# Moving the first pair's weight sums and the last token difference from VectorE to GpSimd, and normalising the last two token tiles one at a time

A Trainium2 kernel in raw Bass, reviewed for correctness before it was run.

## The reference

~~~python
import math
import jax
import jax.numpy as jnp
from jax import lax
import numpy as np
D_MODEL = 2048
BATCH = 1
SEQ = 512
DEPTH = 1
HEAD_DIM = D_MODEL // 16
N_HEADS_MOBA = 6
N_HEADS_FOX = 6
N_HEADS_MEM = 4
W_MOBA = N_HEADS_MOBA * HEAD_DIM
W_FOX = N_HEADS_FOX * HEAD_DIM
W_MEM = N_HEADS_MEM * HEAD_DIM
MIX_WIDTH = W_MOBA + W_FOX + W_MEM
IN_WIDTH = 4 * W_MOBA + 4 * W_FOX + N_HEADS_FOX + 2 * W_MEM
N_MEM = 256
MOBA_BLOCK = 256
MOBA_TOPK = 3
MOBA_Q_CHUNK = 16
FOX_Q_BLOCK = 128
T5_BUCKETS = 32
T5_MAX_DIST = 128
EPS = 1e-6
NEG = -1e30
kernel_name = "hybrid_moba_fox_memory_parallel_heads"
def rms_norm(x, g):
    xf = x.astype(jnp.float32)
    y = xf * lax.rsqrt(jnp.mean(xf * xf, axis=-1, keepdims=True) + EPS)
    return (y * g.astype(jnp.float32)).astype(x.dtype)
def split_heads(t, n_heads):
    b, s, _ = t.shape
    return t.reshape(b, s, n_heads, HEAD_DIM).transpose(0, 2, 1, 3)
def merge_heads(t):
    b, h, s, d = t.shape
    return t.transpose(0, 2, 1, 3).reshape(b, s, h * d)
def t5_bucket(dist):
    n = jnp.maximum(dist, 0)
    max_exact = T5_BUCKETS // 2
    nf = jnp.maximum(n, 1).astype(jnp.float32)
    large = max_exact + (jnp.log(nf / max_exact) / math.log(T5_MAX_DIST / max_exact)
                         * (T5_BUCKETS - max_exact)).astype(jnp.int32)
    large = jnp.minimum(large, T5_BUCKETS - 1)
    return jnp.where(n < max_exact, n, large)
def in_splits():
    sizes = [W_MOBA] * 4 + [W_FOX] * 4 + [N_HEADS_FOX] + [W_MEM] * 2
    return [int(v) for v in np.cumsum(sizes)[:-1]]
def moba_attention(q, k, v, rel_bias):
    b, h, s, dh = q.shape
    nb = -(-s // MOBA_BLOCK)
    pad = nb * MOBA_BLOCK - s
    k_blk = jnp.pad(k, ((0, 0), (0, 0), (0, pad), (0, 0))).reshape(b, h, nb, MOBA_BLOCK, dh)
    v_blk = jnp.pad(v, ((0, 0), (0, 0), (0, pad), (0, 0))).reshape(b, h, nb, MOBA_BLOCK, dh)
    k_mean = jnp.mean(k_blk.astype(jnp.float32), axis=3)
    scale = dh ** -0.5
    kk = max(min(MOBA_TOPK, nb - 1), 1)
    q_blk_id = jnp.arange(s) // MOBA_BLOCK
    gate = jnp.einsum('bhsd,bhnd->bhsn', q, k_mean.astype(q.dtype),
                      preferred_element_type=jnp.float32)
    past = jnp.arange(nb)[None, :] < q_blk_id[:, None]
    gate = jnp.where(past, gate, NEG)
    _, sel = lax.top_k(gate, kk)
    sel_valid = sel < q_blk_id[:, None]
    n_chunks = s // MOBA_Q_CHUNK
    q_c = q.reshape(b, h, n_chunks, MOBA_Q_CHUNK, dh).transpose(2, 0, 1, 3, 4)
    sel_c = sel.reshape(b, h, n_chunks, MOBA_Q_CHUNK, kk).transpose(2, 0, 1, 3, 4)
    val_c = sel_valid.reshape(b, h, n_chunks, MOBA_Q_CHUNK, kk).transpose(2, 0, 1, 3, 4)
    starts = jnp.arange(n_chunks, dtype=jnp.int32) * MOBA_Q_CHUNK
    b_idx = jnp.arange(b)[:, None, None, None]
    h_idx = jnp.arange(h)[None, :, None, None]
    h_idx5 = h_idx[..., None]
    blk_off = jnp.arange(MOBA_BLOCK)
    def chunk_fn(args):
        qc, selc, validc, start = args
        tq = start + jnp.arange(MOBA_Q_CHUNK)
        own = start // MOBA_BLOCK
        k_own = lax.dynamic_index_in_dim(k_blk, own, axis=2, keepdims=False)
        v_own = lax.dynamic_index_in_dim(v_blk, own, axis=2, keepdims=False)
        dist_own = tq[:, None] - (own * MOBA_BLOCK + blk_off)[None, :]
        l_own = jnp.einsum('bhqd,bhkd->bhqk', qc, k_own,
                           preferred_element_type=jnp.float32) * scale
        l_own = l_own + rel_bias[:, t5_bucket(dist_own)]
        l_own = jnp.where(dist_own >= 0, l_own, NEG)
        k_sel = k_blk[b_idx, h_idx, selc]
        v_sel = v_blk[b_idx, h_idx, selc]
        l_sel = jnp.einsum('bhqd,bhqnkd->bhqnk', qc, k_sel,
                           preferred_element_type=jnp.float32) * scale
        dist_sel = tq[None, None, :, None, None] - (selc[..., None] * MOBA_BLOCK + blk_off)
        l_sel = l_sel + rel_bias[h_idx5, t5_bucket(dist_sel)]
        l_sel = jnp.where(validc[..., None], l_sel, NEG)
        l_sel = l_sel.reshape(b, h, MOBA_Q_CHUNK, kk * MOBA_BLOCK)
        p = jax.nn.softmax(jnp.concatenate([l_sel, l_own], axis=-1), axis=-1).astype(v.dtype)
        out = jnp.einsum('bhqm,bhqmd->bhqd', p[..., :kk * MOBA_BLOCK],
                         v_sel.reshape(b, h, MOBA_Q_CHUNK, kk * MOBA_BLOCK, dh))
        out = out + jnp.einsum('bhqk,bhkd->bhqd', p[..., kk * MOBA_BLOCK:], v_own)
        return out.astype(q.dtype)
    out = lax.map(chunk_fn, (q_c, sel_c, val_c, starts))
    return out.transpose(1, 2, 0, 3, 4).reshape(b, h, s, dh)
def forgetting_attention(q, k, v, log_f):
    b, h, s, dh = q.shape
    c = jnp.cumsum(log_f, axis=-1)
    n_blk = s // FOX_Q_BLOCK
    q_c = q.reshape(b, h, n_blk, FOX_Q_BLOCK, dh).transpose(2, 0, 1, 3, 4)
    c_c = c.reshape(b, h, n_blk, FOX_Q_BLOCK).transpose(2, 0, 1, 3)
    starts = jnp.arange(n_blk, dtype=jnp.int32) * FOX_Q_BLOCK
    kpos = jnp.arange(s)
    scale = dh ** -0.5
    def blk_fn(args):
        qb, cb, start = args
        tq = start + jnp.arange(FOX_Q_BLOCK)
        l = jnp.einsum('bhqd,bhkd->bhqk', qb, k, preferred_element_type=jnp.float32) * scale
        l = l + cb[..., None] - c[:, :, None, :]
        l = jnp.where(kpos[None, :] <= tq[:, None], l, NEG)
        p = jax.nn.softmax(l, axis=-1).astype(v.dtype)
        return jnp.einsum('bhqk,bhkd->bhqd', p, v)
    out = lax.map(blk_fn, (q_c, c_c, starts))
    return out.transpose(1, 2, 0, 3, 4).reshape(b, h, s, dh)
def memory_attention(q, k, v):
    l = jnp.einsum('bhqd,bhmd->bhqm', q, k, preferred_element_type=jnp.float32) * (HEAD_DIM ** -0.5)
    p = jax.nn.softmax(l, axis=-1).astype(v.dtype)
    return jnp.einsum('bhqm,bhmd->bhqd', p, v)
def setup_inputs(seed: int = 0) -> dict:
    key = jax.random.key(seed)
    ks = jax.random.split(key, 11)
    f32 = jnp.float32
    x = jax.random.normal(ks[0], (BATCH, SEQ, D_MODEL), f32)
    mem = jax.random.normal(ks[1], (BATCH, N_MEM, D_MODEL), f32)
    w_in = jax.random.normal(ks[2], (DEPTH, D_MODEL, IN_WIDTH), f32) * D_MODEL ** -0.5
    b_forget = 2.0 + 0.5 * jax.random.normal(ks[3], (DEPTH, N_HEADS_FOX), f32)
    w_mem_kv = jax.random.normal(ks[4], (DEPTH, D_MODEL, 2 * W_MEM), f32) * D_MODEL ** -0.5
    w_out = jax.random.normal(ks[5], (DEPTH, MIX_WIDTH, D_MODEL), f32) * MIX_WIDTH ** -0.5
    g_pre = 1.0 + 0.1 * jax.random.normal(ks[6], (DEPTH, D_MODEL), f32)
    g_post = 1.0 + 0.1 * jax.random.normal(ks[7], (DEPTH, D_MODEL), f32)
    g_mem = 1.0 + 0.1 * jax.random.normal(ks[8], (DEPTH, D_MODEL), f32)
    rel_bias = 0.5 * jax.random.normal(ks[9], (N_HEADS_MOBA, T5_BUCKETS), f32)
    return {"x": x, "mem": mem, "w_in": w_in, "b_forget": b_forget, "w_mem_kv": w_mem_kv,
            "w_out": w_out, "g_pre": g_pre, "g_post": g_post, "g_mem": g_mem,
            "rel_bias": rel_bias}
def reference(x, mem, w_in, b_forget, w_mem_kv, w_out, g_pre, g_post, g_mem, rel_bias):
    for layer in range(DEPTH):
        h = rms_norm(x, g_pre[layer])
        proj = jnp.einsum('bsd,de->bse', h, w_in[layer])
        qa, ka, va, ga, qb, kb, vb, gb, fb, qm, gm = jnp.split(proj, in_splits(), axis=-1)
        out_a = moba_attention(split_heads(qa, N_HEADS_MOBA), split_heads(ka, N_HEADS_MOBA),
                               split_heads(va, N_HEADS_MOBA), rel_bias)
        log_f = jax.nn.log_sigmoid((fb + b_forget[layer]).astype(jnp.float32)).transpose(0, 2, 1)
        out_b = forgetting_attention(split_heads(qb, N_HEADS_FOX), split_heads(kb, N_HEADS_FOX),
                                     split_heads(vb, N_HEADS_FOX), log_f)
        mkv = jnp.einsum('bmd,de->bme', rms_norm(mem, g_mem[layer]), w_mem_kv[layer])
        km, vm = jnp.split(mkv, 2, axis=-1)
        out_m = memory_attention(split_heads(qm, N_HEADS_MEM), split_heads(km, N_HEADS_MEM),
                                 split_heads(vm, N_HEADS_MEM))
        y = jnp.concatenate([merge_heads(out_a) * jax.nn.silu(ga),
                             merge_heads(out_b) * jax.nn.silu(gb),
                             merge_heads(out_m) * jax.nn.silu(gm)], axis=-1)
        o = jnp.einsum('bse,ed->bsd', y, w_out[layer])
        x = x + rms_norm(o, g_post[layer])
    return x
_drawn_inputs = setup_inputs
def setup_inputs(seed=0):
    import zlib
    import numpy as np
    out = dict(_drawn_inputs(seed))
    spreads = {}
    factors = {'g_mem': 2.897}
    for name, (base, spread) in spreads.items():
        noise = np.random.default_rng([zlib.crc32(name.encode()), seed]).standard_normal(out[name].shape)
        drawn = base * np.exp(spread * noise) if base else spread * noise
        out[name] = jnp.asarray(drawn.astype(out[name].dtype))
    for name, factor in factors.items():
        out[name] = (out[name] * factor).astype(out[name].dtype)
    return out
~~~

## The kernel before

This version passed the check below.

Parts that the change does not touch are left out, as marked.

~~~python
import math
from contextlib import ExitStack
import numpy as np
import concourse.bass as bass
from concourse import mybir
F32 = mybir.dt.float32
F32R = mybir.dt.float32r
BF16 = mybir.dt.bfloat16
ALU = mybir.AluOpType
ACTF = mybir.ActivationFunctionType
AX_X = mybir.AxisListType.X
P = 128
D = 2048
S = 512
T2 = S // 2
KT = D // P
KH = KT // 2
QB = S // P
NMEM = 256
MB = NMEM // P
DH = 128
NA, NB, NM = 6, 6, 4
NAB = NA + NB
NH = NAB + NM
WG = NA * DH
SCALE = DH ** -0.5
EPS = 1e-6
NEG = -1e30
BIG = 3e38
BUCKETS, MAX_DIST = 32, 128
TABLE = 640
COL_F = 8 * WG
COL_QM = COL_F + NB
COL_GM = COL_QM + NM * DH
PW = KH * P
RAW = 6
RING = 3
OUT_RING = 5
SUMS = 3
STRIPS_MEM = 2 * NM
MEM_PIECES = 2 * STRIPS_MEM
PAIRS = NM + 2 * NAB
PRODUCTS = 7
OPERANDS = MEM_PIECES + PRODUCTS * PAIRS
PIECES = MEM_PIECES + 4 * PAIRS
OCH = D // 512
OUT_GROUPS = OCH // 2
SUBS = KH // 2
TILES = MB + QB
LAST_TILE = NAB - 1 - KH
TOK_A, TOK_B, TOK_C, TOK_D, TOK_E, TOK_F, TOK_G = range(7)
R11, R21, R22, R12 = range(4)
WHOLE = {TOK_A: 0, TOK_D: 1, TOK_F: 2}
LATE = {TOK_B: 0, TOK_C: 1, TOK_E: 2, TOK_G: 3}
Y_PART = {TOK_A: (0, 0), TOK_B: (0, 0), TOK_D: (1, 0), TOK_E: (0, 1), TOK_F: (1, 1), TOK_G: (1, 0)}
Y_ORDER = [TOK_A, TOK_D, TOK_B, TOK_C, TOK_E, TOK_G, TOK_F]
LATE_ORDER = [TOK_B, TOK_C, TOK_E, TOK_G]
PIECE_OF = {TOK_A: R11, TOK_D: R12, TOK_G: R22}
SUM_OF = {TOK_B: 0, TOK_C: 1, TOK_E: 2, TOK_F: 3}
SUM_USER = [TOK_B, TOK_C, TOK_E, TOK_F]
DRAM_SUM = {TOK_B: ((1, 0), (1, 1)), TOK_C: (None, (0, 0)), TOK_E: ((0, 0), (1, 0)), TOK_F: (None, (0, 1))}
CHAINED = {TOK_C: TOK_B, TOK_F: TOK_C}
SUM_QUARTERS = [(g, i, j) for i in (TOK_B, TOK_E, TOK_C, TOK_F) for g in (0, 1) for j in range(4)]
LOAD_AFTER = {5: 2, 6: 3, 7: 4, 9: 5}
TURN_AFTER = {3: (1, 0), 4: (1, 1), 5: (2, 0)}
TURNS = 4 * (TILES - MB)
ROOTS = 4
WARM_UP = 12
KEEP_WARM = 4
BETWEEN_HALVES = 10
SERIES = [1.0 / (2 * k + 1) for k in range(8, 0, -1)]
LOW_AT = [P * i * (i + 1) // 2 for i in range(QB - 1)]
MASK_PARTS = QB + QB - 2
def quarters_of(p):
    return [n for n in range(len(SUM_QUARTERS)) if 2 + 3 * n // 4 == p]
def operand(p, i):
    return MEM_PIECES + PRODUCTS * p + i
def piece(p, j):
    return MEM_PIECES + 4 * p + j
OUT_PRODUCTS = [(0, TOK_A), (0, TOK_D), (1, TOK_A)] + [
    (g, i) for g in range(OUT_GROUPS) for i in (TOK_B, TOK_C, TOK_E, TOK_F) + ((TOK_D,) if g else ()) + (TOK_G,)]
STEPS = [(g, i, j) for g, i in OUT_PRODUCTS for j in ((0, 2, 3, 1) if (g, i) == (0, TOK_D) else range(SUBS))]
STEP_OF = {step: n for n, step in enumerate(STEPS)}
OUT_PART = {TOK_A: (0, 0), TOK_D: (0, 1), TOK_G: (1, 1)}
LAST_STEPS = len(STEPS) - SUBS
X_AFTER = (LAST_STEPS - 5, LAST_STEPS - 1)
FINISH_DURING = {LAST_STEPS - SUBS + 1: (0, 2), LAST_STEPS - SUBS + 2: (1, 3)}
# ... lines 88 to 128 left out
def build(nc, x, mem, w_in, b_forget, w_mem_kv, w_out, g_pre, g_post, g_mem, rel_bias, buckets, out):
    ctx = ExitStack()
    with ctx:
        base = [(nc.sbuf_base + 31) // 32 * 32]
        def place(name, shape, dt, at=None):
            off = base[0] if at is None else at
            t = nc.alloc_sbuf_tensor_at(name, shape, dt, offset=off)
# ... lines 136 to 196 left out
        def token_operand(i):
            both = both_parts(i)
            return both[:, :, 0], both[:, :, 1]
        def token_f32(i):
            return parts_f32[:, LATE[i], :, 1] if i in LATE else whole_f32[:, WHOLE[i], :, 1]
        def mem_tile(part, kt):
# ... lines 203 to 212 left out
        def pb(name):
            return ctx.enter_context(nc.psum_tensor(name, [P, S], F32))
# ... lines 215 to 227 left out
        table_dram = nc.dram_tensor("table_dram", [NA, TABLE], F32).ap()
        toep_dram = nc.dram_tensor("toep_dram", [NA * P, S], F32).ap()
        negc_dram = nc.dram_tensor("negc_dram", [NB, S], F32).ap()
        y_dram = nc.dram_tensor("y_dram", [NH * P, S], F32).ap()
        sum_dram = {(g, i): nc.dram_tensor(f"sum_dram{g}{i}", [KH * P, S], F32).ap()
                    for g in range(OUT_GROUPS) for i in SUM_OF}
        y_dram_v = y_dram.rearrange("(e p) s -> p e s", p=P)
        def sem(name):
            return ctx.enter_context(nc.semaphore(name))
# ... lines 237 to 345 left out
        def turn_ps(pair, b):
            return mem_ps[b] if pair == 0 else tile_ps[b % 4]
        def raw_tile(m):
            return raw[:, m % RAW]
        def sum_tile(p, s):
            return sums[:, (4 * p + s) % SUMS]
        def first_taken(engine, p, half):
# ... lines 353 to 390 left out
        def _(sp):
            def load_tile(t):
                if t == 4:
                    sp.wait_ge(bank_turned, 8)
                    sp.wait_ge(squares_done, 1)
                if t == 5:
                    sp.wait_ge(mem_squared, 1)
                sp.dma_start(stage[:, t % 4], token_tile(t)).then_inc(stage_landed[t - MB], 16)
            def load_memory(half):
                cols = slice(D // 2 * half, D // 2 * (half + 1))
                for i in range(MB):
                    sp.dma_start(stage[:, i, cols], token_tile(i)[:, cols]).then_inc(mem_landed[i][half], 16)
            def load(m, src):
                before = m - RAW
                if before >= PIECES:
                    sp.wait_ge(lo_done, out_operand(STEPS[before - PIECES]) + 1)
                elif before >= MEM_PIECES:
                    p, j = divmod(before - MEM_PIECES, 4)
                    if j == R22:
                        sp.wait_ge(lo_done, operand(p, TOK_G) + 1)
                    else:
                        sp.wait_ge(sum_done, 4 * p + (4 if j == R12 else 3))
                elif before >= 0:
                    sp.wait_ge(lo_done, before + 1)
                sp.dma_start(raw_tile(m).rearrange("p (k n) -> p k n", n=src.shape[-1]), src
                             ).then_inc(raw_landed[m % RAW], 16)
            for t in range(STRIPS_MEM):
                for half in range(2):
                    if t == 0:
                        load_memory(half)
                    load(2 * t + half, w_kv_v[:, KH * half:KH * (half + 1), P * t:P * (t + 1)])
                    if 2 * t + half in LOAD_AFTER:
                        load_tile(LOAD_AFTER[2 * t + half])
                if t == 4:
                    sp.dma_start(relT[0:BUCKETS], rel_bias.rearrange("h b -> b h"),
                                 allow_slow_non_contiguous=True).then_inc(rel_landed, 16)
                    sp.dma_start(hot[:], buckets).then_inc(rel_landed, 16)
                    sp.dma_start(bfor[:], b_forget.rearrange("a h -> h a"),
# ... lines 429 to 486 left out
            def load_y(i):
                k, t = Y_PART[i]
                sp.wait_ge(used, operand(last_pair, i) + 1)
                for e0, e1 in ((0, LAST_TILE), (LAST_TILE + 1, KH)) if k else ((0, KH),):
                    sp.dma_start(token_f32(i)[:, e0:e1], y_dram_v[:, KH * k + e0:KH * k + e1, T2 * t:T2 * (t + 1)]
# ... lines 492 to 510 left out
            load_steps(X_AFTER[0], X_AFTER[1])
            sp.wait_ge(used, product_end(1, TOK_C))
            load_x(0)
            load_x(1)
# ... lines 515 to 522 left out
        def _(pe):
# ... lines 524 to 529 left out
            def strip(t, between):
                if t >= 3:
                    pe.wait_ge(mem_free, t - 2 if t < 5 else t - 1)
                for half in range(2):
                    pe.wait_ge(lo_done, 2 * t + half + 1)
                    w = weights(2 * t + half)
                    for k in range(KH):
# ... lines 537 to 544 left out
            def product(p, i):
# ... lines 546 to 565 left out
                if packed(p):
                    pe.wait_ge(hi_done, operand(p, i) + 1)
                    for k in range(KH):
                        pe.matmul(bank[:], w[:, 0, k], both[:, k], start=i in (TOK_A, TOK_B) and k == 0, stop=False,
                                  skip_group_check=True)
                pe.wait_ge(lo_done, operand(p, i) + 1)
                for k in range(KH):
                    if packed(p):
# ... lines 574 to 579 left out
            def turn_tiles(pair, half):
                for b in range(4 * half, 4 * half + 4):
                    n = 8 * pair + b
                    if b % 4 == 0:
                        for i in range(2):
                            if pair == 0:
                                pe.wait_ge(mem_landed[i][half], 16)
                            else:
                                pe.wait_ge(tile_scaled, 2 * (pair - 1) + i + 1)
                    if pair == 0 and b == 7:
                        pe.wait_ge(bank_taken, 1)
                    if n >= 12:
                        pe.wait_ge(bank_f32, n - 11)
                    for j in range(2):
                        kt = 2 * b + j
                        for i in range(2):
                            last = pe.transpose(turn_ps(pair, b)[:, 2 * P * j + P * i:2 * P * j + P * (i + 1)],
                                                stage[:, (2 * pair + i) % 4, P * kt:P * (kt + 1)], ident[:])
                    last.then_inc(bank_turned, 1)
            def turn_v_mem(m):
                pe.wait_ge(mem_free, NM + m + 1)
# ... lines 601 to 844 left out
        def _(act):
# ... lines 846 to 863 left out
            def hi_out(step):
                g, i, j = step
                n = out_operand(step)
                m = out_piece(step)
                act.wait_ge(raw_landed[m % RAW], 16 * (m // RAW + 1))
                at = STEP_OF[step]
                if at < RING:
                    act.wait_ge(used, n - RING + 1)
                elif at < OUT_RING:
                    act.wait_ge(lo_done, operand(last_pair, TOK_F) + 1)
                else:
                    act.wait_ge(used, n - OUT_RING + 1)
                hi(n, out_slot(step)[:, 0], raw_tile(m))
            def squares(t):
                if t >= MB:
                    act.wait_ge(stage_landed[t - MB], 16)
                    act.wait_ge(squares_done, t - 1)
                act.activation(waste[:], stage[:, t % 4], ACTF.Square, accum_out=sq[:, t:t + 1]
                               ).then_inc(squares_done, 1)
            def root(count, col, n=1, source=squares_done):
                act.wait_ge(source, count)
                act.activation(stat[:, 1, col:col + n], sq[:, col:col + n], ACTF.Sqrt, scale=1.0 / D, bias=eps[:]
                               ).then_inc(root_done, 1)
            def hi_memory(b0, b1):
                for b in range(b0, b1):
                    act.wait_ge(bank_turned, b + 1)
                    for j in range(2):
                        kt = 2 * b + j
# ... lines 892 to 894 left out
            def take_tokens(pair, half):
                dst = token_f32({(1, 0): TOK_B, (1, 1): TOK_G, (2, 0): TOK_E, (2, 1): TOK_F}[pair, half])
                for b in range(4 * half, 4 * half + 4):
                    act.wait_ge(bank_turned, 8 * pair + b + 1)
                    for j in range(2):
                        kt = 2 * b + j
# ... lines 901 to 908 left out
            def hi_late(i):
                if i == TOK_B:
                    act.wait_ge(used, MEM_PIECES)
                    act.wait_ge(parts_made, 1)
                if i in (TOK_C, TOK_E):
                    act.wait_ge(parts_made, 5)
                if i == TOK_G:
                    act.wait_ge(late_f32, 1)
                act.activation(late[:, LATE[i], :, 0], token_f32(i), ACTF.Copy).then_inc(late_hi, 1)
            def take_product(p, i):
                if i in (TOK_A, TOK_B, TOK_C):
                    act.wait_ge(used, operand(p, i) + 1)
                cols = slice(0, S if packed(p) else T2)
                parts = slice(0, 2 if packed(p) else 1)
# ... lines 923 to 941 left out
            def low_half(p, i):
                act.wait_ge(used, operand(p, i) + 1)
                if i == TOK_D:
                    act.wait_ge(e_less_six, p + 1)
# ... lines 946 to 949 left out
            def first_strip(p, i):
# ... lines 951 to 956 left out
                else:
                    act.wait_ge(used, operand(p, i) + 1)
                head = MHead(p) if p < NM else ABHead((p - NM) // 2)
                if half == 0:
                    act.wait_ge(scores_done, head.scores)
                act.activation(q[:, 0, cols], bank[:, 0:T2], ACTF.Copy, scale=SCALE).then_inc(q_hi, 1)
            def second_strip(p, i):
# ... lines 964 to 968 left out
                else:
                    if packed(p):
                        act.wait_ge(merged, merge_count(p, TOK_G))
                    else:
                        act.wait_ge(used, operand(p, i) + 1)
                    src = d_ps[p % 2][:, 0:T2]
                if p >= NM and (p - NM) % 2 == 0:
# ... lines 976 to 1034 left out
            for half in range(2):
                act.wait_ge(mem_landed[0][half], 16)
            squares(0)
            hi_mem(4)
            hi_mem(5)
            act.wait_ge(mem_squared, 1)
            root(1, 0, MB)
            squares(2)
            root(2, 2)
            hi_mem(6)
            squares(3)
            root(3, 3)
            hi_mem(7)
            hi_keys(0)
            squares(4)
            hi_mem(8)
            hi_keys(1)
            hi_mem(9)
            hi_keys(2)
            take_tokens(1, 0)
            hi_mem(10)
            squares(5)
            root(5, 4, 2)
            hi_mem(11)
            hi_keys(3)
            take_tokens(1, 1)
            hi_mem(12)
            hi_mem(13)
            for i, (bank, lo_, hi_) in enumerate(table_banks):
                act.wait_ge(table_made, i + 1)
                act.activation(table[:, lo_:hi_], bank[0:NA, 0:hi_ - lo_], ACTF.Copy).then_inc(table_copied, 1)
            take_tokens(2, 0)
            hi_mem(14)
            act.wait_ge(forget_landed, 32)
            act.wait_ge(wf_cleared, 2)
            act.activation(wf[:, 0, :, 0:NB], wf_raw[:, 0:KH], ACTF.Copy, scale=-1.0)
            act.activation(wf[:, 1, :, 0:NB], wf_raw[:, KH:KT], ACTF.Copy)
            act.activation(wf[:, 2, :, 0:NB], wf_raw[:, 0:KH], ACTF.Copy)
# ... lines 1073 to 1144 left out
            for p in range(PAIRS):
                for i in range(PRODUCTS):
# ... lines 1147 to 1152 left out
                    if p == last_pair and i == TOK_E:
                        act.wait_ge(y_landed[TOK_A], 16)
                        hi_y(TOK_A)
                    after_operand(p, i)
# ... lines 1157 to 1240 left out
        def _(dve):
            steps = [0]
            def chain(ins):
                steps[0] += 1
                ins.then_inc(stat_step, 1)
                dve.wait_ge(stat_step, steps[0])
            def minus(dst, a_, hi_):
                return dve.tensor_tensor(dst, a_, hi_.bitcast(F32), ALU.subtract)
            def lo_mem(n):
                dve.wait_ge(hi_done, n + 1)
                minus(ring[:, n % RING, 1], raw_tile(n), ring[:, n % RING, 0]).then_inc(lo_done, 1)
            def add_weights(p, i):
                if i not in SUM_OF:
                    return
                s = SUM_OF[i]
                for j in {0: (R21, R22), 1: (R11,), 2: (R11, R21), 3: (R12,)}[s]:
                    m = piece(p, j)
                    dve.wait_ge(raw_landed[m % RAW], 16 * (m // RAW + 1))
                before = 4 * p + s - SUMS
                if before >= 0:
                    dve.wait_ge(lo_done, operand(before // 4, SUM_USER[before % 4]) + 1)
                if s == 1:
                    dve.wait_ge(sum_done, 4 * p + 1)
                elif s == 3:
                    dve.wait_ge(sum_done, 4 * p + 2)
                elif s == 0 and p > 0:
                    dve.wait_ge(sum_done, 4 * p)
                one, two = {0: (raw_tile(piece(p, R21)), raw_tile(piece(p, R22))),
                            1: (sum_tile(p, 0), raw_tile(piece(p, R11))),
                            2: (raw_tile(piece(p, R11)), raw_tile(piece(p, R21))),
                            3: (sum_tile(p, 1), raw_tile(piece(p, R12)))}[s]
                dve.tensor_tensor(sum_tile(p, s), one, two, ALU.add).then_inc(sum_done, 1)
            def lo_operand(p, i):
                n = operand(p, i)
                dve.wait_ge(hi_done, n + 1)
                src = sum_tile(p, SUM_OF[i]) if i in SUM_OF else raw_tile(piece(p, PIECE_OF[i]))
                minus(ring[:, n % RING, 1], src, ring[:, n % RING, 0]).then_inc(lo_done, 1)
            def lo_out(step):
                dve.wait_ge(hi_done, out_operand(step) + 1)
                slot = out_slot(step)
                minus(slot[:, 1], raw_tile(out_piece(step)), slot[:, 0]).then_inc(lo_done, 1)
            def rstd(count, col, meanwhile=lambda: None, n=1):
                c = slice(col, col + n)
                dve.tensor_scalar(stat[:, 0, c], sq[:, c], 1.0 / D, EPS, ALU.mult, ALU.add)
                meanwhile()
                dve.wait_ge(root_done, count)
                chain(dve.reciprocal(stat[:, 2, c], stat[:, 1, c]))
                if n == 1:
                    chain(dve.scalar_tensor_tensor(out=stat[:, 3, c], in0=stat[:, 2, c], scalar=stat[:, 2, c],
                                                   in1=stat[:, 0, c], op0=ALU.mult, op1=ALU.mult))
                else:
                    chain(dve.tensor_tensor(stat[:, 3, c], stat[:, 2, c], stat[:, 2, c], ALU.mult))
                    chain(dve.tensor_tensor(stat[:, 3, c], stat[:, 3, c], stat[:, 0, c], ALU.mult))
                chain(dve.tensor_scalar(stat[:, 3, c], stat[:, 3, c], -0.5, 1.5, ALU.mult, ALU.add))
                chain(dve.tensor_tensor(stat[:, 4, c], stat[:, 2, c], stat[:, 3, c], ALU.mult))
            def scale_tiles(root_count, t, n=1):
                dve.wait_ge(squares_done, t + n - 1)
                rstd(root_count, t, n=n)
                for i in range(t, t + n):
                    one = stage[:, i % 4]
                    dve.tensor_scalar(one, one, stat[:, 4, i:i + 1], None, ALU.mult).then_inc(tile_scaled, 1)
            def lo_memory(b0, b1):
                for b in range(b0, b1):
                    dve.wait_ge(bank_hi, b + 1)
                    for j in range(2):
                        kt = 2 * b + j
                        last = dve.scalar_tensor_tensor(
                            out=mem_tile(1, kt), in0=turn_ps(0, b)[:, T2 * j:T2 * (j + 1)],
                            scalar=gains[:, 0, kt:kt + 1], in1=mem_tile(0, kt).bitcast(F32),
                            op0=ALU.mult, op1=ALU.subtract)
                    last.then_inc(bank_taken, 1)
            def lo_whole(i):
                dve.wait_ge(whole_hi, WHOLE[i] + 1)
                if i == TOK_F:
                    dve.wait_ge(parts_made, 5)
                high, low = tok[:, WHOLE[i], :, 0], tok[:, WHOLE[i], :, 1]
                if i == TOK_A:
                    last = dve.scalar_tensor_tensor(out=low, in0=token_f32(TOK_B), scalar=-1.0, in1=high.bitcast(F32),
                                                    op0=ALU.mult, op1=ALU.subtract)
                else:
                    last = minus(low, token_f32(TOK_G if i == TOK_D else TOK_F), high)
                last.then_inc(whole_ready, 1)
            def difference_b():
                dve.wait_ge(bank_f32, TURNS - 4)
                dve.wait_ge(whole_ready, 1)
                dve.tensor_tensor(token_f32(TOK_B), token_f32(TOK_B), token_f32(TOK_E), ALU.subtract
                                  ).then_inc(parts_made, 1)
            def parts_c_e(half):
                dve.wait_ge(bank_f32, TURNS - 2 + 2 * half)
                dve.wait_ge(parts_made, 1)
                k = slice(SUBS * half, SUBS * (half + 1))
                f, b, c, e = (token_f32(i)[:, k] for i in (TOK_F, TOK_B, TOK_C, TOK_E))
                dve.tensor_tensor(c, f, b, ALU.add).then_inc(parts_made, 1)
                dve.tensor_tensor(e, e, f, ALU.subtract).then_inc(parts_made, 1)
            def lo_late(i):
                dve.wait_ge(late_hi, LATE_ORDER.index(i) + 1)
                minus(late[:, LATE[i], :, 1], token_f32(i), late[:, LATE[i], :, 0]).then_inc(late_ready, 1)
            def gated(head):
                dve.wait_ge(pv_done, head.hh + 1)
                dve.wait_ge(gate_ready, 2 * (head.hh + 1))
                if head.hh > 0:
                    dve.wait_ge(y_stored, 16 * head.hh)
                bank = pt_ps[0]
                dve.scalar_tensor_tensor(out=ybuf[:], in0=bank[:], scalar=0.5, in1=gate[:], op0=ALU.mult,
                                         op1=ALU.mult).then_inc(y_raw, 1)
            def take_product(p, i):
                parts = slice(0, 2 if packed(p) else 1)
                if i == TOK_C:
                    dve.wait_ge(six_taken, p + 1)
                    dve.wait_ge(five_taken, p + 1)
                    dve.tensor_tensor(halves(e_ps)[:, parts], halves(e_ps)[:, parts], one_six[:, parts], ALU.subtract
                                      ).then_inc(e_less_six, 1)
                if i == TOK_E:
                    dve.wait_ge(used, operand(p, i) + 1)
                    last = dve.tensor_tensor(five[:, parts], halves(d_ps[p % 2])[:, parts], five[:, parts], ALU.add)
                    if packed(p):
# ... lines 1357 to 1360 left out
            def merge(p, i):
# ... lines 1362 to 1365 left out
                if i != TOK_G and (p - NM) % 2:
# ... lines 1367 to 1369 left out
                    dst = vT[:, T2 * half:T2 * (half + 1)]
                dve.tensor_tensor(dst, high, low, ALU.add).then_inc(merged, 1)
            def first_strip(p, i):
                if p >= NM and (p - NM) % 2:
# ... lines 1374 to 1378 left out
                dve.scalar_tensor_tensor(out=q[:, 1, cols], in0=bank[:, 0:T2], scalar=SCALE, in1=q[:, 0, cols].bitcast(F32),
                                         op0=ALU.mult, op1=ALU.subtract).then_inc(q_ready, 1)
            def second_strip(p, i):
                late = i == TOK_E
# ... lines 1383 to 1394 left out
                dve.scalar_tensor_tensor(out=gate[:, cols], in0=gate[:, cols], scalar=1.0, in1=src, op0=ALU.add,
                                         op1=ALU.mult).then_inc(gate_ready, 1)
            def copy_v_mem(t):
                dve.wait_ge(used, 2 * t + 2)
                if t > NM:
                    dve.wait_ge(v_turned, t - NM)
                dve.tensor_tensor(vT[:, 0:NMEM], mem_strip(t), rstd_mem[:], ALU.mult).then_inc(mem_free, 1)
            def lo_v(count, lo_, src, hi_):
                dve.wait_ge(v_hi, count + 1)
# ... lines 1404 to 1406 left out
            def row_max(head, i):
                dve.wait_ge(scores_done, head.scores + i + 1)
                if head.memory:
# ... lines 1410 to 1412 left out
                    dve.wait_ge(max_done, 2 * head.m + i + 1)
                    dve.tensor_scalar(negmax[:, two], rowmax[:, two], -1.0, None, ALU.mult).then_inc(negmax_ready, 1)
                    return
                n = P * (i + 1)
# ... lines 1417 to 1427 left out
            def invert(head, pair):
                dve.wait_ge(exp_done, head.scores + (pair + 1 if head.memory else 2 * pair + 2))
                two = slice(2 * pair, 2 * pair + 2)
                dve.reciprocal(rinv[:, two], rowsum[:, two]).then_inc(rinv_ready, 1)
            def lo_pt(head, g):
                dve.wait_ge(pt_hi, head.pt + g + 1)
# ... lines 1434 to 1445 left out
            def take_keys(m):
                dve.wait_ge(used, 2 * m + 2)
                if m > 0:
                    dve.wait_ge(k_taken, m)
                dve.tensor_tensor(k_mem[:], mem_strip(m), rstd_mem[:], ALU.mult).then_inc(mem_free, 1)
            def lo_keys(m):
                dve.wait_ge(k_hi, m + 1)
                minus(kmv[:, 2 * m + 1], k_mem[:], kmv[:, 2 * m]).then_inc(k_taken, 1)
            lo_mem(2)
            lo_mem(3)
            for half in range(2):
                dve.wait_ge(mem_landed[1][half], 16)
            dve.tensor_tensor_reduce(waste_mem[:], stage[:, 1], stage[:, 1], 1.0, 0.0, ALU.mult, ALU.add,
                                     sq[:, 1:2]).then_inc(mem_squared, 1)
            lo_mem(4)
            dve.wait_ge(mem_squared, 1)
            dve.wait_ge(squares_done, 1)
            rstd(1, 0, lambda: lo_mem(5), MB)
            for i in range(MB):
                dve.tensor_scalar(rstd_diag[:, i], ident[:], stat[:, 4, i:i + 1], None, ALU.mult).then_inc(diag_ready, 1)
            dve.wait_ge(rstd_spread, 1)
            chain(dve.tensor_copy(rstd_mem[:], c_ps[:, 0:NMEM]))
            take_keys(0)
            lo_mem(6)
            scale_tiles(2, 2)
            lo_mem(7)
            scale_tiles(3, 3)
            lo_keys(0)
            take_keys(1)
            lo_mem(8)
            lo_keys(1)
            take_keys(2)
            lo_mem(9)
            lo_keys(2)
            take_keys(3)
            lo_mem(10)
            lo_whole(TOK_A)
            lo_mem(11)
            scale_tiles(4, 4, 2)
            lo_keys(3)
            dve.wait_ge(forget_landed, 32)
            dve.tensor_tensor(wf_sum[:], wf_raw[:, 0:KH], wf_raw[:, KH:KT], ALU.add).then_inc(wf_cleared, 1)
            copy_v_mem(NM)
            lo_mem(12)
            lo_mem(13)
            lo_whole(TOK_D)
            copy_v_mem(NM + 1)
            lo_mem(14)
            difference_b()
            dve.wait_ge(wf_hi, 1)
            dve.wait_ge(wf_cleared, 2)
            dve.scalar_tensor_tensor(out=wf[:, 0, :, 32:32 + NB], in0=wf_raw[:, 0:KH], scalar=-1.0,
                                     in1=wf[:, 0, :, 0:NB].bitcast(F32), op0=ALU.mult, op1=ALU.subtract)
            minus(wf[:, 1, :, 32:32 + NB], wf_raw[:, KH:KT], wf[:, 1, :, 0:NB])
            minus(wf[:, 2, :, 32:32 + NB], wf_raw[:, 0:KH], wf[:, 2, :, 0:NB])
            minus(wf[:, 3, :, 32:32 + NB], wf_sum[:], wf[:, 3, :, 0:NB]).then_inc(wf_ready, 1)
            lo_mem(15)
            lo_v_mem(0)
            parts_c_e(0)
            copy_v_mem(NM + 2)
            parts_c_e(1)
            lo_whole(TOK_F)
            lo_v_mem(1)
            copy_v_mem(NM + 3)
            lo_operand(0, 0)
            add_weights(0, 1)
            lo_v_mem(2)
            lo_late(TOK_B)
            lo_operand(0, 1)
            lo_v_mem(3)
            add_weights(0, 2)
            dve.wait_ge(parts_made, 5)
            dve.tensor_tensor(token_f32(TOK_G), token_f32(TOK_G), token_f32(TOK_C), ALU.subtract).then_inc(late_f32, 1)
            lo_operand(0, 2)
            lo_late(TOK_C)
            def forget_series(n):
                z, e, s2, p = fbuf[:, 0], fbuf[:, 1], fbuf[:, 2], fbuf[:, 3]
                last = len(SERIES) + 3
                if n > last:
                    return
                dve.wait_ge(f_series, n + 1)
                if n == 0:
                    dve.tensor_tensor(e, e, p, ALU.mult).then_inc(f_series, 1)
                elif n == 1:
                    dve.tensor_tensor(s2, e, e, ALU.mult).then_inc(f_series, 1)
                elif n == 2:
                    dve.tensor_scalar(p, s2, SERIES[0], None, ALU.mult).then_inc(f_series, 1)
                elif n < last - 1:
                    dve.scalar_tensor_tensor(out=p, in0=p, scalar=SERIES[n - 2], in1=s2, op0=ALU.add, op1=ALU.mult
# ... lines 1535 to 1538 left out
                else:
                    dve.wait_ge(f_pool, 4)
                    dve.tensor_tensor(z, p, z, ALU.subtract).then_inc(f_parts, 1)
            def before_operand(p, i):
                head = head_before(p)
# ... lines 1544 to 1552 left out
            def after_operand(p, i):
# ... lines 1554 to 1563 left out
                if p == 0 and i == TOK_E:
                    dve.wait_ge(f_low, 1)
                    dve.scalar_tensor_tensor(out=fbuf[:, 0], in0=f_ps[0:NB, :], scalar=bfor[:, 0:1], in1=fbuf[:, 1],
                                             op0=ALU.add, op1=ALU.add).then_inc(f_z, 1)
                if p == 1 and i == TOK_G:
                    dve.wait_ge(f_den, 1)
# ... lines 1570 to 1572 left out
                if p == NM - 1 and i == TOK_G:
                    dve.wait_ge(f_parts, 1)
                    dve.tensor_tensor_scan(fbuf[:, 1], fbuf[:, 3], fbuf[:, 0], 0.0, ALU.add, ALU.add).then_inc(f_scan, 1)
                head = head_before(p)
                if head is not None and head.memory:
# ... lines 1578 to 1588 left out
                elif head is not None and p == head.pair_g:
# ... lines 1590 to 1592 left out
                    if i == 4:
                        row_max(head, 2)
                        row_max(head, 3)
                        if p == last_pair:
                            lo_y(TOK_A, 1).then_inc(y_ready, 1)
                        lo_pt(head, 0)
                elif head is not None:
# ... lines 1600 to 1610 left out
            def lo_y(i, count, e0=0, e1=KH):
# ... lines 1612 to 1617 left out
                return minus(low, whole, high)
            def add_y(i, one, two, op):
                dve.tensor_tensor(token_f32(i), token_f32(one), token_f32(two), op).then_inc(y_sum, 1)
            def last_gated():
                dve.wait_ge(pv_done, NH)
# ... lines 1623 to 1628 left out
            def y_work(n):
# ... lines 1630 to 1653 left out
                if n == 11:
                    dve.wait_ge(y_sum, 3)
                    lo_y(TOK_C, 6).then_inc(y_ready, 1)
                if n == 12:
                    add_y(TOK_E, TOK_E, TOK_F, ALU.subtract)
# ... lines 1659 to 1664 left out
            def gain(g, i, b):
# ... lines 1666 to 1671 left out
                src = o if i == TOK_E else result_bank(g, i, b)[:]
                dve.tensor_tensor(o, src, gpost[:, S * n:S * (n + 1)], ALU.mult).then_inc(o_gained, 1)
            def out_taken(g, i):
                if i == TOK_C:
# ... lines 1676 to 1696 left out
            def finish(m, s, meanwhile):
                dve.wait_ge(part_done, max(n for n, r in enumerate(results) if r[2] == s) + 1)
                dve.tensor_reduce(sq[:, s:s + 1], part[:, s], AX_X, ALU.add).then_inc(ssq_done, 1)
                dve.wait_ge(ssq_done, m + 1)
                rstd(ROOTS + 1 + m, s, meanwhile)
                dve.wait_ge(xres_landed[s], 16)
                for j in range(OCH):
                    o = result_tile(s, j)
                    dve.wait_ge(o_gained, [r[2:] for r in results].index((s, j)) + 1)
                    dve.scalar_tensor_tensor(out=o, in0=o, scalar=stat[:, 4, s:s + 1], in1=xres[s][:, S * j:S * (j + 1)],
                                             op0=ALU.mult, op1=ALU.add).then_inc(final_done, 1)
            lo_out(STEPS[3])
            for n, (g, i, j) in enumerate(STEPS):
# ... lines 1710 to 1726 left out
        def _(pool):
            pool.memset(waste[:, 0:S], 0.0).then_inc(pool_consts, 1)
            pool.memset(ident[:], 0.0).then_inc(f_pool, 1)
            pool.memset(eps[:], EPS).then_inc(pool_consts, 1)
            pool.memset(ones[:], 1.0).then_inc(pool_consts, 1)
            pool.memset(mask[:], 0.0).then_inc(f_pool, 1)
            pool.wait_ge(f_pool, 2)
            pool.affine_select(out=ident[:], in_=ident[:], compare_op=ALU.not_equal, fill=1.0, base=0,
                               pattern=[[-1, P]], channel_multiplier=1).then_inc(pool_consts, 1)
            pool.affine_select(out=mask[:], in_=mask[:], compare_op=ALU.is_ge, fill=NEG, base=0,
                               pattern=[[-1, P]], channel_multiplier=1).then_inc(pool_consts, 1)
            steps = [2]
            def chain(ins):
                steps[0] += 1
                ins.then_inc(f_pool, 1)
                pool.wait_ge(f_pool, steps[0])
            pool.wait_ge(bank_turned, 16)
            pool.memset(wf[:].bitcast(F32), 0.0).then_inc(wf_cleared, 1)
            z, e, s2, p = fbuf[:, 0], fbuf[:, 1], fbuf[:, 2], fbuf[:, 3]
            pool.wait_ge(f_z, 1)
            chain(pool.tensor_scalar(s2, z, 0.0, 2.0, ALU.min, ALU.mult))
            pool.tensor_tensor(s2, s2, z, ALU.subtract).then_inc(f_neg, 1)
            chain(pool.tensor_scalar(z, z, 0.0, None, ALU.min))
            pool.wait_ge(f_exp, 1)
            pool.tensor_scalar(p, e, 2.0, None, ALU.add).then_inc(f_den, 1)
            def add_quarter(n):
                g, i, j = SUM_QUARTERS[n]
                pool.wait_ge(sum_copied[n % 2], 16 * (n // 2 + 1))
                if n > 0:
                    pool.wait_ge(sum_added, 16 * n)
                pool.dma_start(rows_of(sum_dram[g, i], j), rows_of(w_out_block(g, *DRAM_SUM[i][1]), j),
                               accum_op=ALU.add).then_inc(sum_added, 16)
            def mask_bias(a):
                pool.wait_ge(bias_landed, 16 * (a + 1))
                pool.tensor_tensor(bias[:, S - P:S], bias[:, S - P:S], mask[:], ALU.add).then_inc(bias_masked, 1)
                for i in range(QB - 1):
                    diagonal = slice(LOW_AT[i] + P * i, LOW_AT[i] + P * (i + 1))
# ... lines 1764 to 1774 left out
_INS = ["x", "mem", "w_in", "b_forget", "w_mem_kv", "w_out", "g_pre", "g_post", "g_mem", "rel_bias"]
def kernel(**inputs):
# ... lines 1777 to 1782 left out
    for name in _INS + ["buckets"]:
        a = bucket_rows() if name == "buckets" else _np.ascontiguousarray(inputs[name])
        arrays[f"in_{name}_dram"] = a
        args.append(nc.dram_tensor(f"in_{name}_dram", a.shape, _mybir.dt.from_np(a.dtype), kind="ExternalInput").ap())
    args.append(nc.dram_tensor("out_dram", (1, S, D), _mybir.dt.float32, kind="ExternalOutput").ap())
# ... lines 1788 to 1791 left out
~~~

## The change

The change takes work off VectorE where the memory strips give way to the first head pair. GpSimd now forms the first three Strassen-style weight sums and the `TOK_G` token difference, after the staging tiles have been transposed and the weight pieces have landed. Token tiles 4 and 5 get separate square roots and scalings, so tile 4 need not wait for tile 5. Semaphore waits are added where the kernel before relied on VectorE's program order.

~~~diff
--- before.py
+++ after.py
@@ -63,9 +63,9 @@
 SUM_QUARTERS = [(g, i, j) for i in (TOK_B, TOK_E, TOK_C, TOK_F) for g in (0, 1) for j in range(4)]
 LOAD_AFTER = {5: 2, 6: 3, 7: 4, 9: 5}
 TURN_AFTER = {3: (1, 0), 4: (1, 1), 5: (2, 0)}
 TURNS = 4 * (TILES - MB)
-ROOTS = 4
+ROOTS = 5
 WARM_UP = 12
 KEEP_WARM = 4
 BETWEEN_HALVES = 10
 SERIES = [1.0 / (2 * k + 1) for k in range(8, 0, -1)]
@@ -409,8 +409,10 @@
                     if j == R22:
                         sp.wait_ge(lo_done, operand(p, TOK_G) + 1)
                     else:
                         sp.wait_ge(sum_done, 4 * p + (4 if j == R12 else 3))
+                        if p == 0 and j == R11:
+                            sp.wait_ge(lo_done, operand(0, TOK_A) + 1)
                 elif before >= 0:
                     sp.wait_ge(lo_done, before + 1)
                 sp.dma_start(raw_tile(m).rearrange("p (k n) -> p k n", n=src.shape[-1]), src
                              ).then_inc(raw_landed[m % RAW], 16)
@@ -1046,16 +1048,17 @@
             root(3, 3)
             hi_mem(7)
             hi_keys(0)
             squares(4)
+            root(4, 4)
             hi_mem(8)
             hi_keys(1)
             hi_mem(9)
             hi_keys(2)
             take_tokens(1, 0)
             hi_mem(10)
             squares(5)
-            root(5, 4, 2)
+            root(5, 5)
             hi_mem(11)
             hi_keys(3)
             take_tokens(1, 1)
             hi_mem(12)
@@ -1252,8 +1255,10 @@
             def add_weights(p, i):
                 if i not in SUM_OF:
                     return
                 s = SUM_OF[i]
+                if p == 0 and s < SUMS:
+                    return
                 for j in {0: (R21, R22), 1: (R11,), 2: (R11, R21), 3: (R12,)}[s]:
                     m = piece(p, j)
                     dve.wait_ge(raw_landed[m % RAW], 16 * (m // RAW + 1))
                 before = 4 * p + s - SUMS
@@ -1261,9 +1266,9 @@
                     dve.wait_ge(lo_done, operand(before // 4, SUM_USER[before % 4]) + 1)
                 if s == 1:
                     dve.wait_ge(sum_done, 4 * p + 1)
                 elif s == 3:
-                    dve.wait_ge(sum_done, 4 * p + 2)
+                    dve.wait_ge(sum_done, 4 * p + (2 if p else SUMS))
                 elif s == 0 and p > 0:
                     dve.wait_ge(sum_done, 4 * p)
                 one, two = {0: (raw_tile(piece(p, R21)), raw_tile(piece(p, R22))),
                             1: (sum_tile(p, 0), raw_tile(piece(p, R11))),
@@ -1292,14 +1297,13 @@
                     chain(dve.tensor_tensor(stat[:, 3, c], stat[:, 2, c], stat[:, 2, c], ALU.mult))
                     chain(dve.tensor_tensor(stat[:, 3, c], stat[:, 3, c], stat[:, 0, c], ALU.mult))
                 chain(dve.tensor_scalar(stat[:, 3, c], stat[:, 3, c], -0.5, 1.5, ALU.mult, ALU.add))
                 chain(dve.tensor_tensor(stat[:, 4, c], stat[:, 2, c], stat[:, 3, c], ALU.mult))
-            def scale_tiles(root_count, t, n=1):
-                dve.wait_ge(squares_done, t + n - 1)
-                rstd(root_count, t, n=n)
-                for i in range(t, t + n):
-                    one = stage[:, i % 4]
-                    dve.tensor_scalar(one, one, stat[:, 4, i:i + 1], None, ALU.mult).then_inc(tile_scaled, 1)
+            def scale_tile(t):
+                dve.wait_ge(squares_done, t)
+                rstd(t, t)
+                one = stage[:, t % 4]
+                dve.tensor_scalar(one, one, stat[:, 4, t:t + 1], None, ALU.mult).then_inc(tile_scaled, 1)
             def lo_memory(b0, b1):
                 for b in range(b0, b1):
                     dve.wait_ge(bank_hi, b + 1)
                     for j in range(2):
@@ -1333,8 +1337,10 @@
                 dve.tensor_tensor(c, f, b, ALU.add).then_inc(parts_made, 1)
                 dve.tensor_tensor(e, e, f, ALU.subtract).then_inc(parts_made, 1)
             def lo_late(i):
                 dve.wait_ge(late_hi, LATE_ORDER.index(i) + 1)
+                if i == TOK_C:
+                    dve.wait_ge(late_f32, 1)
                 minus(late[:, LATE[i], :, 1], token_f32(i), late[:, LATE[i], :, 0]).then_inc(late_ready, 1)
             def gated(head):
                 dve.wait_ge(pv_done, head.hh + 1)
                 dve.wait_ge(gate_ready, 2 * (head.hh + 1))
@@ -1466,23 +1472,24 @@
             dve.wait_ge(rstd_spread, 1)
             chain(dve.tensor_copy(rstd_mem[:], c_ps[:, 0:NMEM]))
             take_keys(0)
             lo_mem(6)
-            scale_tiles(2, 2)
+            scale_tile(2)
             lo_mem(7)
-            scale_tiles(3, 3)
+            scale_tile(3)
             lo_keys(0)
             take_keys(1)
             lo_mem(8)
             lo_keys(1)
             take_keys(2)
             lo_mem(9)
             lo_keys(2)
             take_keys(3)
+            scale_tile(4)
             lo_mem(10)
             lo_whole(TOK_A)
             lo_mem(11)
-            scale_tiles(4, 4, 2)
+            scale_tile(5)
             lo_keys(3)
             dve.wait_ge(forget_landed, 32)
             dve.tensor_tensor(wf_sum[:], wf_raw[:, 0:KH], wf_raw[:, KH:KT], ALU.add).then_inc(wf_cleared, 1)
             copy_v_mem(NM)
@@ -1507,16 +1514,12 @@
             lo_whole(TOK_F)
             lo_v_mem(1)
             copy_v_mem(NM + 3)
             lo_operand(0, 0)
-            add_weights(0, 1)
             lo_v_mem(2)
             lo_late(TOK_B)
             lo_operand(0, 1)
             lo_v_mem(3)
-            add_weights(0, 2)
-            dve.wait_ge(parts_made, 5)
-            dve.tensor_tensor(token_f32(TOK_G), token_f32(TOK_G), token_f32(TOK_C), ALU.subtract).then_inc(late_f32, 1)
             lo_operand(0, 2)
             lo_late(TOK_C)
             def forget_series(n):
                 z, e, s2, p = fbuf[:, 0], fbuf[:, 1], fbuf[:, 2], fbuf[:, 3]
@@ -1741,8 +1744,22 @@
                 ins.then_inc(f_pool, 1)
                 pool.wait_ge(f_pool, steps[0])
             pool.wait_ge(bank_turned, 16)
             pool.memset(wf[:].bitcast(F32), 0.0).then_inc(wf_cleared, 1)
+            def add_first(s, one, two):
+                pool.tensor_tensor(sum_tile(0, s), one, two, ALU.add).then_inc(sum_done, 1)
+            pool.wait_ge(bank_turned, 4 * TILES)
+            for j in (R11, R21, R22):
+                m = piece(0, j)
+                pool.wait_ge(raw_landed[m % RAW], 16 * (m // RAW + 1))
+            add_first(0, raw_tile(piece(0, R21)), raw_tile(piece(0, R22)))
+            pool.wait_ge(sum_done, 1)
+            add_first(1, sum_tile(0, 0), raw_tile(piece(0, R11)))
+            pool.wait_ge(parts_made, 5)
+            pool.wait_ge(whole_ready, 2)
+            pool.tensor_tensor(token_f32(TOK_G), token_f32(TOK_G), token_f32(TOK_C), ALU.subtract).then_inc(late_f32, 1)
+            pool.wait_ge(sum_done, 2)
+            add_first(2, raw_tile(piece(0, R11)), raw_tile(piece(0, R21)))
             z, e, s2, p = fbuf[:, 0], fbuf[:, 1], fbuf[:, 2], fbuf[:, 3]
             pool.wait_ge(f_z, 1)
             chain(pool.tensor_scalar(s2, z, 0.0, 2.0, ALU.min, ALU.mult))
             pool.tensor_tensor(s2, s2, z, ALU.subtract).then_inc(f_neg, 1)
~~~

## The check

The check is the build for the chip, then a run in the instruction-level simulator with its race detector on. The run must end, and the outputs must be finite and agree with the reference within bounds. The ways it can end:

A. it passes
B. a data race: two accesses to the same memory (SBUF, PSUM or DRAM) that nothing orders, a PSUM bank conflict among them
C. a semaphore race: a wait that different increments can meet, or an increment or clear that is not ordered with a wait and can change what the wait sees
D. deadlock or hang: instructions wait on each other for ever, whether the build finds the cycle, the simulator stops, or the run times out
E. NaN or inf turns up in an output or on the way
F. wrong values: finite, but they differ from the reference by more than the check allows
G. a read of memory that was never written or still holds another tile's data, or an access out of bounds
H. the build refuses the kernel: no space, an operand or instruction that the hardware rules do not allow, or a check of the builder such as low-precision accumulation
I. the chip stops the program with an error

## The review, before the run

**Sum slots and `sum_done`.** For pair 0, GpSimd writes slots 0, 1 and 2 and raises `sum_done` to 1, 2 and 3, with waits for 1 and 2 between. VectorE returns early for those three, and its remaining sum (s=3) waits for `4 * p + (2 if p else SUMS)` = 3 before raising it to 4. The increments from the two engines are therefore totally ordered.
- s=3 overwrites slot 0. The readers of slot 0 are GpSimd's second add (covered by `sum_done` ≥ 3) and the high and low splits of `TOK_B` (covered by `lo_done`, since `before` = 0).
- Pair 1, s=0 takes slot 1 after `sum_done` ≥ 4 and `TOK_C`'s low part. Pair 1, s=1 takes slot 2 after `TOK_E`'s.
- VectorE's low split reads GpSimd's sums through ScalarE. This holds if the unseen high split waits on `sum_done`, which it already needed when VectorE was the writer.

**Raw weight slots.** Pieces 16, 17 and 18 sit in slots 4, 5 and 0, and GpSimd waits for 48, 48 and 64.
- R11 is refilled by load 22. `sum_done` ≥ 3 no longer implies VectorE's `TOK_A` split, and the added `lo_done` ≥ 17 restores that.
- R21 is read only by sums 0 and 2, so `sum_done` ≥ 3 suffices.
- R22 waits for `TOK_G`'s low part, which follows sum 0 transitively.
- R12 waits for `sum_done` ≥ 4, still raised by VectorE.

**Token difference.** GpSimd rewrites `token_f32(TOK_G)` from G and C.
- `parts_made` ≥ 5 means one `TOK_B` difference plus two halves of C and E, so C is complete.
- `whole_ready` ≥ 2 means `lo_whole(TOK_D)`, the last reader of the old G, is done. ScalarE's high copy came before it.
- `lo_late(TOK_C)` overwrites C in place and now waits for `late_f32`.
- `hi_late(TOK_G)` already waits for `late_f32`, and `lo_late(TOK_G)` follows it through `late_hi`.

**Normalisation.** Squares of tiles 0, 2, 3, 4 and 5 on ScalarE give `squares_done` 1 to 5; tile 1 uses `mem_squared`. Roots are now memory, 2, 3, 4, 5, so `rstd(t, t)` matches its count and `ROOTS = 5` moves the final four to 6–9. `tile_scaled` still rises four times in tile order. The single-column `rstd` path was already used for tiles 2 and 3. Each engine touches its own `stat` column or waits for the other.

**Deadlock.**
- GpSimd waits on 24 transposed banks (3 pairs × 8), early raw loads, and VectorE work that precedes `lo_operand(0, 0)`. None of these needs a sum or `late_f32`.
- `scale_tile(4)` follows `lo_keys(2)`, so ScalarE has already passed `root(4, 4)`.
- GpSimd finishes its sums before waiting on `f_z`, which VectorE raises after `TOK_E`.

**Legality.** The new GpSimd operands are SBUF fp32, with the shapes VectorE used. GpSimd does not touch PSUM. The GPSIMD Engine Reference says consecutive instructions there are not a barrier between its cores, and the dependent second add has a semaphore wait. The arithmetic is unchanged.

**Least trust: the first GpSimd write to `sums`.** It can now run while the last memory strips are still in flight, and the placement lines are hidden. Previously it followed `copy_v_mem(NM + 3)` and `lo_operand(0, 0)` on VectorE. The guard is `pool.wait_ge(bank_turned, 4 * TILES)`. If `sums` shares space with `stage`, 24 transposed banks cover every use: squares precede scaling, scaling precedes transposing, and the reloads come earlier. `wf` waits for 16 in the same style, which suggests this layout. If `sums` instead overlaps a buffer that VectorE or TensorE still uses at the end of the strips, this is a race. Nothing visible points that way.

Chances: A 79%, B 10%, C 3%, D 3%, E 1%, F 2%, G 1%, H 1%, I 0%.

Forecast: A

## The result

The version passed the check. It also gave the right result on a Trainium2 chip.

## An earlier try

An earlier version of this change failed with a data race:

~~~text
RaceCondition: Single-core race (core 0)
WRITE(raw_51) without proper synchronization with prior op READ(raw_51) which is DVE instruction #97, but this WRITE is only synchronized with DVE instructions through #93. The current op is SDMA packets on HWDGE queue of SP (qSPDynamicHW) engines 0,1,2,3,4,5,6,7,8,9,10,11,12,13,14,15 (#35 on engine 0).
Prior Instruction I-8970 : DVE TensorTensor wait:S[hi_done]>=17 out=[dt.float32r@ring_52_set+3072:[[6144, 128], [1, 1024]]] in=[dt.float32@raw_51_set+4096:[[6144, 128], [1, 1024]], dt.float32@ring_52_set+2048:[[6144, 128], [1, 1024]]] op=AluOpType.subtract  update:S[lo_done]++1
Current Instruction I-167 :  SP DMACopy wait:S[sum_done]>=3 out=[dt.float32@raw_51_set+4096:[[6144, 128], [128, 8], [1, 128]]] in=[dt.float32@in_w_in_dram_set+7352966:[[7174, 128], [918272, 8], [1, 128]]] queue=qSPDynamicHW mode=Copy oob_is_err=True cce_op=AluOpType.bypass single_packet=False ant_dge_precooked=True  update:S[raw_landed4]+=16
Prior Instruction Traceback:
  File 
~~~

From that version to this one:

~~~diff
--- before.py
+++ after.py
@@ -404,18 +404,20 @@
                 before = m - RAW
                 if before >= PIECES:
                     sp.wait_ge(lo_done, out_operand(STEPS[before - PIECES]) + 1)
                 elif before >= MEM_PIECES:
                     p, j = divmod(before - MEM_PIECES, 4)
                     if j == R22:
                         sp.wait_ge(lo_done, operand(p, TOK_G) + 1)
                     else:
                         sp.wait_ge(sum_done, 4 * p + (4 if j == R12 else 3))
+                        if p == 0 and j == R11:
+                            sp.wait_ge(lo_done, operand(0, TOK_A) + 1)
                 elif before >= 0:
                     sp.wait_ge(lo_done, before + 1)
                 sp.dma_start(raw_tile(m).rearrange("p (k n) -> p k n", n=src.shape[-1]), src
                              ).then_inc(raw_landed[m % RAW], 16)
             for t in range(STRIPS_MEM):
                 for half in range(2):
                     if t == 0:
                         load_memory(half)
                     load(2 * t + half, w_kv_v[:, KH * half:KH * (half + 1), P * t:P * (t + 1)])
@@ -1330,18 +1332,20 @@
             def parts_c_e(half):
                 dve.wait_ge(bank_f32, TURNS - 2 + 2 * half)
                 dve.wait_ge(parts_made, 1)
                 k = slice(SUBS * half, SUBS * (half + 1))
                 f, b, c, e = (token_f32(i)[:, k] for i in (TOK_F, TOK_B, TOK_C, TOK_E))
                 dve.tensor_tensor(c, f, b, ALU.add).then_inc(parts_made, 1)
                 dve.tensor_tensor(e, e, f, ALU.subtract).then_inc(parts_made, 1)
             def lo_late(i):
                 dve.wait_ge(late_hi, LATE_ORDER.index(i) + 1)
+                if i == TOK_C:
+                    dve.wait_ge(late_f32, 1)
                 minus(late[:, LATE[i], :, 1], token_f32(i), late[:, LATE[i], :, 0]).then_inc(late_ready, 1)
             def gated(head):
                 dve.wait_ge(pv_done, head.hh + 1)
                 dve.wait_ge(gate_ready, 2 * (head.hh + 1))
                 if head.hh > 0:
                     dve.wait_ge(y_stored, 16 * head.hh)
                 bank = pt_ps[0]
                 dve.scalar_tensor_tensor(out=ybuf[:], in0=bank[:], scalar=0.5, in1=gate[:], op0=ALU.mult,
                                          op1=ALU.mult).then_inc(y_raw, 1)
~~~

## Which parts matter

Each of these was run through the same check:

- the change without its part at lines 67 to 413 (from `ROOTS = 4`) of the kernel before: failed with a data race ("RaceCondition: Single-core race (core 0) / WRITE(raw_51) without proper synchronization with prior op READ(raw_51) which is DVE instruction #97, but this WRITE is only synchronized with DVE instructions through #93. The current op is SDMA packets on HWDGE queue of SP (qSPDynamicHW) engines 0,1,2,3,4,5,6,7,8,9,10,11,12,13,14,15 (#35 on engine 0). / Prior Instruction I-8970 : DVE TensorTensor wait:S[hi_done]>=17 out=[dt.float32r@ring_52_set+3072:[[6144, 128], [1, 1024]]] in=[dt.float32@raw_51_set+4096:[[6144, 128], [1, 1024]], dt.float32@ring_52_set+2048:[")
- the change without its part at lines 1511 to 1745 (from `add_weights(0, 1)`) of the kernel before: deadlocked ("DeadlockException: Deadlock detected! / simulate(): machine quiescent with 12 timeline(s) still parked — deadlock: /   core 0 I-11132: parked on SemWait { wait: SyncWait { sync_type: semaphore, id: 173, ant_name: Some("f_z"), wait_mode: sem_ge_imm, wait_value: Some(1), wait_reg: None }, receive_overhead_ns: 35 }")

## Why

**The refill of R11's raw slot decides the case.** Piece `piece(0, R11)` is number 16 and lies in slot 16 % 6 = 4. Load 22 refills that slot, with `before` = 16.

- In the kernel before, `sum_done` reached 3 through VectorE's own sums. VectorE also did `lo_operand(0, 0)`, which reads the same raw slot. A wait for 3 therefore covered that read through VectorE's program order.
- The change moves the first three sums to GpSimd, and that implication is lost. GpSimd's third sum waits for `parts_made` and `whole_ready`, and for nothing at or after `lo_operand(0, 0)`.

Both racing runs show this. The reader was a `DVE TensorTensor wait:S[hi_done]>=17`, which is operand 16. The writer was an SP copy, printed in the earlier try with `wait:S[sum_done]>=3`, ordered only "through #93" while the reader was #97. If `lo_v_mem(1)` issues one VectorE instruction (its body is left out), #93 is the last instruction of `parts_c_e(1)`, which raises `parts_made` to 5. That is the wait GpSimd takes.

The added line `sp.wait_ge(lo_done, operand(0, TOK_A) + 1)` waits for 17, which `lo_operand(0, 0)` itself raises. Later pairs still have VectorE raise `sum_done`, so `p == 0` is enough.

**The other raw slots need no new wait.** R21 is read only by sums 0 and 2, so `sum_done` ≥ 3 covers it. R22 waits for the low part of `TOK_G`. R12 waits for `sum_done` ≥ 4, which VectorE still raises.

**`sum_done` has two engines raising it, one after the other.** VectorE's fourth sum waits for `4 * p + (2 if p else SUMS)` = 3. A wait for 2 could have let VectorE's increment stand in for GpSimd's third. No run tests that value.

**The early return and the GpSimd sums are one unit.** With lines 1511 to 1745 left out, VectorE's `add_weights` still returns for the first three sums and GpSimd forms none. `sum_done` then stays at 0. The printed parked wait is on `f_z`, which in the printed code only GpSimd waits for. VectorE raises that in `after_operand(0, TOK_E)`, which in its code comes after `lo_operand(0, 1)`. That split waits for ScalarE's high part of a sum nobody writes. GpSimd's wait is thus a consequence of the missing sums. Which engine stuck first is not shown, since ScalarE's wait is left out.

**The `TOK_G` difference.** GpSimd reads C and rewrites G after `parts_made` ≥ 5 and `whole_ready` ≥ 2. `lo_late(TOK_C)` then overwrites C in place, and `late_hi` ≥ 2 says nothing about the difference. Before, the two relied on VectorE's order; now `dve.wait_ge(late_f32, 1)` keeps them apart. This wait arrived with the R11 fix, and no run removes it alone. By the printed code it closes no cycle, because everything GpSimd needs from VectorE for the difference precedes `lo_late(TOK_C)` in VectorE's code.

**Roots.** The roots are memory, 2, 3, 4 and 5, so tile t has root count t and square count t. `ROOTS = 5` moves the final waits to 6–9. With 4, the first final wait would be met by tile 5's root. The run that left this line out also left out the R11 wait and stopped at that race, so the effect of `ROOTS` alone was not run.

**Not settled.** The placement of `sums` is left out. That `bank_turned` ≥ 24 is the right guard for GpSimd's first write rests on the passing run. Whether `whole_ready` ≥ 2 is needed beside `parts_made` ≥ 5, which VectorE raises later in its code, was not run.

## On a chip

This version also gave the right result on a Trainium2 chip, so no fault on the chip is known; timings that run did not meet are untested. The Trainium skill's GPSIMD Engine Reference warns that consecutive GpSimd instructions do not order its cores against each other; here, by the code, the dependent sum is elementwise on the same partitions and also waits with `pool.wait_ge(sum_done, 1)`.

## The review in hindsight

The forecast was right. The step that decided it was "`sum_done` ≥ 3 no longer implies VectorE's `TOK_A` split, and the added `lo_done` ≥ 17 restores that." The earlier try and the run without that part failed on exactly this slot, with the reader waiting for `hi_done` ≥ 17. The check that `lo_late(TOK_C)` "now waits for `late_f32`" names the other wait added between the two versions.

The least trusted place was the first GpSimd write to `sums`, whose layout is left out; no run faulted it, and no run tried it without its guard. The place the runs show to be fragile was the R11 refill, which the review called restored, and rightly. The deadlock argument was sound, and the run with the GpSimd block left out agrees that the sums must come from GpSimd before the kernel can move on.

## What to carry to other kernels

When work moves from one engine to another, list every wait on the semaphore it raises and ask what else that wait used to prove through the old engine's program order. Here a DMA's wait on `sum_done` had also covered an unrelated read of the same slot, and the added wait on the reader's own semaphore restored it. When the old engine skips the work, check that the new engine raises the same counts, or waits downstream can park for ever. The wait named first in a deadlock report may lie far from the missing increment.
